# A change to a kernel

A Trainium2 kernel in raw Bass. Each change is traced through the code before it is run; then its result is given, and at the end why.

## The inputs

From the reference program:

~~~python
D_MODEL = 1024
BATCH = 1
SEQ = 512
DEPTH = 2
CTX_LEN = 256
GRID_W = 64
N_MIXERS = 2
N_CONV_LAYERS = (DEPTH + 1) // 2
N_RET_LAYERS = DEPTH // 2
CONV_WIDTH = 31
RET_HEADS = 4
RET_DK = D_MODEL // RET_HEADS
RET_DV = D_MODEL // RET_HEADS
RET_QK = RET_HEADS * RET_DK
RET_V = RET_HEADS * RET_DV
RET_IN = 2 * RET_QK + 3 * RET_V
RET_CHUNK = 128
FFN_DIM = ((8 * D_MODEL // 3 + 127) // 128) * 128
FFN_CONV_WIDTH = 3
ROPE_BASE = 10000.0
NORM_EPS = 1e-6
GN_EPS = 1e-5
kernel_name = "hybrid_conformer_retention_dit"
_drawn_inputs = setup_inputs
def setup_inputs(seed: int = 0) -> dict:
    key = jax.random.key(seed)
    ks = jax.random.split(key, 32)
    f32 = jnp.float32
    d, f = D_MODEL, FFN_DIM
    na, nb = N_CONV_LAYERS, N_RET_LAYERS
    def nrm(k, shape, scale):
        return jax.random.normal(k, shape, f32) * scale
    base_decay = jnp.asarray(np.log(-np.log(1.0 - 2.0 ** (-5.0 - np.arange(RET_HEADS)))), dtype=f32)
    return {
        "x": nrm(ks[0], (BATCH, SEQ, d), 1.0),
        "c": nrm(ks[1], (BATCH, d), 1.0),
        "ctx": nrm(ks[2], (BATCH, CTX_LEN, d), 1.0),
        "c_ctx": nrm(ks[3], (d,), 1.0),
        "ada_w": nrm(ks[4], (DEPTH, d, 6 * d), 0.5 * d ** -0.5),
        "ada_b": nrm(ks[5], (DEPTH, 6 * d), 0.01),
        "norm1_g": 1.0 + nrm(ks[6], (DEPTH, d), 0.02),
        "norm2_g": 1.0 + nrm(ks[7], (DEPTH, d), 0.02),
        "conv_pw1_w": nrm(ks[8], (na, d, 2 * d), d ** -0.5),
        "conv_pw1_b": nrm(ks[9], (na, 2 * d), 0.01),
        "conv_dw_w": nrm(ks[10], (na, CONV_WIDTH, d), CONV_WIDTH ** -0.5),
        "conv_dw_b": nrm(ks[11], (na, d), 0.01),
        "conv_ln_g": 1.0 + nrm(ks[12], (na, d), 0.02),
        "conv_ln_b": nrm(ks[13], (na, d), 0.01),
        "conv_pw2_w": nrm(ks[14], (na, d, d), d ** -0.5),
        "conv_pw2_b": nrm(ks[15], (na, d), 0.01),
        "ret_w_in": nrm(ks[16], (nb, d, RET_IN), d ** -0.5),
        "ret_w_out": nrm(ks[17], (nb, RET_V, d), RET_V ** -0.5),
        "ret_decay_f": base_decay[None, :] + nrm(ks[18], (nb, RET_HEADS), 0.01),
        "ret_decay_b": base_decay[None, :] + nrm(ks[19], (nb, RET_HEADS), 0.01),
        "ret_gn_f": 1.0 + nrm(ks[20], (nb, RET_V), 0.02),
        "ret_gn_b": 1.0 + nrm(ks[21], (nb, RET_V), 0.02),
        "ffn_w_in": nrm(ks[22], (DEPTH, d, 2 * f), d ** -0.5),
        "ffn_dw_w": nrm(ks[23], (DEPTH, FFN_CONV_WIDTH, f), FFN_CONV_WIDTH ** -0.5),
        "ffn_dw_b": nrm(ks[24], (DEPTH, f), 0.01),
        "ffn_w_out": nrm(ks[25], (DEPTH, f, d), f ** -0.5),
        "final_g": 1.0 + nrm(ks[26], (d,), 0.02),
    }
def setup_inputs(seed=0):
    import zlib
    import numpy as np
    out = dict(_drawn_inputs(seed))
    spreads = {}
    factors = {'ada_b': 2.978,
     'norm1_g': 5.068,
     'norm2_g': 6.264,
     'conv_pw1_b': 8.0,
     'conv_dw_b': 8.0,
     'conv_ln_g': 8.0,
     'conv_ln_b': 8.0,
     'conv_pw2_b': 8.0,
     'ret_gn_f': 8.0,
     'ret_gn_b': 8.0,
     'ffn_dw_b': 8.0,
     'final_g': 2.792}
    for name, (base, spread) in spreads.items():
        noise = np.random.default_rng([zlib.crc32(name.encode()), seed]).standard_normal(out[name].shape)
        drawn = base * np.exp(spread * noise) if base else spread * noise
        out[name] = __import__('jax').numpy.asarray(drawn.astype(out[name].dtype))
    for name, factor in factors.items():
        out[name] = (out[name] * factor).astype(out[name].dtype)
    return out
~~~

## The kernel

This version passes the check below. Parts that the changes do not touch are left out, as marked.

~~~python
from contextlib import ExitStack
import concourse.bass as bass
from concourse import mybir
F32 = mybir.dt.float32
F32R = mybir.dt.float32r
ALU = mybir.AluOpType
ACT = mybir.ActivationFunctionType
ds = bass.ds
P = 128
D = 1024
KT = D // P
LAT, CTX = 512, 256
# ... lines 13 to 29 left out
RING = 4
PW1, PW2 = 0, KT
FFN0 = PW2 + KT // 2
FFN_BLOCKS = FT + 4 * len(CHUNKS)
RET = FFN0 + FFN_BLOCKS
RET_OUT = RET + 5 * HEADS
# ... lines 36 to 38 left out
NORM_PARTS = [3, 3, 3, 3, 2, 2]
PARTS_BEFORE = [sum(NORM_PARTS[:n]) for n in range(7)]
# ... lines 41 to 84 left out
def backbone(nc, x, c, ctx_tok, c_ctx, ada_w, ada_b, norm1_g, norm2_g, pw1_w, pw1_b, dw_w, dw_b, ln_g, ln_b,
             pw2_w, pw2_b, ret_w_in, ret_w_out, decay_f, decay_b, gn_f, gn_b, ffn_w_in, ffn_dw_w, ffn_dw_b,
             ffn_w_out, final_g, eye, ages, tri_low, tri_up, rope_row, rope_col, token_cols, out):
    with ExitStack() as stack:
        def sb(name, shape, dt=F32, where=stack):
            return where.enter_context(nc.sbuf_tensor(name, shape, dt))
        def sem(name):
            return stack.enter_context(nc.semaphore(name))
# ... lines 93 to 115 left out
        tcol = sb("tcol", [P, 6])
# ... lines 117 to 133 left out
        with ExitStack() as ph:
# ... lines 135 to 141 left out
            decay = sb("decay", [P, 2, LAT], F32, ph)
            iota = sb("iota", [P, LAT], F32, ph)
# ... lines 144 to 155 left out
        norm_buf = [tmp[:, 0], tmp[:, 1], sq[:, 0], sq[:, 1]]
        q_dec = tmp[:, 0:2, :].rearrange("p a b -> p (a b)")[:, 0:2 * LAT].rearrange("p (a b) -> p a b", a=2)
        rot = tmp[:, 0:2, :].rearrange("p a b -> p (a b)")[:, 2 * LAT:3 * LAT]
        cosd = rstd[:, 0:LAT]
        gate = sq[:, 0:2, :].rearrange("p a b -> p (a b)")[:, 0:LT * DH].rearrange("p (a b) -> p a b", a=LT)
        gn_row = sq[:, 0:2, :].rearrange("p a b -> p (a b)")[:, LT * DH:LT * DH + 2 * DH].rearrange(
            "p (a b) -> p a b", a=2)
        kctx = scores[:, 0, 0:4 * DH].rearrange("p (d t v) -> p d t v", d=2, t=CT)
        vctx = scores[:, 1, 0:2 * DH].rearrange("p (t v) -> p t v", t=CT)
        xin = conv[:, :, :].rearrange("p a b -> p (a b)")[:, 0:6 * D].rearrange("p (t d) -> p t d", t=6)
        prow = tmp[:, :, :].rearrange("p a b -> p (a b)")[:, 0:768].rearrange("p (a b) -> p a b", b=P)
        otok = conv[:, :, :].rearrange("p a b -> p (a b)")[:, 0:LT * D].rearrange("p (t d) -> p t d", t=LT)
        ps = stack.enter_context(nc.psum_tensor("ps", [P, 8, 512], F32))
        raw_ready = [sem(f"raw_ready{r}") for r in range(RING)]
        hi_ready = sem("hi_ready")
        lo_ready = sem("lo_ready")
        unit_done = sem("unit_done")
        slot_read = [sem("slot_read0"), sem("slot_read1")]
        par_rows = sem("par_rows")
        consts_in = sem("consts_in")
        eye_in = sem("eye_in")
        ages_in = sem("ages_in")
        tokens_in = [sem("tokens_in0"), sem("tokens_in1"), sem("tokens_in2")]
        ada_first_in = [sem(f"ada_first_in{g}") for g in range(4)]
        part_done = sem("part_done")
        stat_sq = sem("stat_sq")
        stat_used = sem("stat_used")
        filled = sem("filled")
        par_T = sem("par_T")
        par_ready = sem("par_ready")
        silu_c_ready = sem("silu_c_ready")
        ada_in = [sem("ada_in0"), sem("ada_in1")]
        ada_done = sem("ada_done")
        ada_row_ready = sem("ada_row_ready")
        ada_T = sem("ada_T")
        mod_sum = sem("mod_sum")
        mod_ready = sem("mod_ready")
        xT_done = sem("xT_done")
# ... lines 194 to 207 left out
        h_lo_ready = sem("h_lo_ready")
# ... lines 209 to 224 left out
        age_ready = sem("age_ready")
# ... lines 226 to 246 left out
        def stat_bank(norm, t):
            bank = (1, 4, 5)[t] if norm < 2 else 6 + (PARTS_BEFORE[norm] + t) % 2
# ... lines 249 to 261 left out
        @block.sync
        def _(sp):
            for n, (lo, rows, src) in enumerate([
                    (0, 96, ada_b.rearrange("l (t p) -> (l t) p", p=P)),
                    (NORM1, 16, norm1_g.rearrange("l (t p) -> (l t) p", p=P)),
                    (NORM2, 16, norm2_g.rearrange("l (t p) -> (l t) p", p=P)),
                    (PW1_B, 16, pw1_b.rearrange("l (t p) -> (l t) p", p=P)),
                    (DW_B, 8, dw_b.rearrange("l (t p) -> (l t) p", p=P)),
                    (LN_G, 8, ln_g.rearrange("l (t p) -> (l t) p", p=P)),
                    (LN_B, 8, ln_b.rearrange("l (t p) -> (l t) p", p=P)),
                    (PW2_B, 8, pw2_b.rearrange("l (t p) -> (l t) p", p=P)),
                    (FFN_DW_B, 44, ffn_dw_b.rearrange("l (t p) -> (l t) p", p=P)),
                    (FINAL_G, 8, final_g.rearrange("(t p) -> t p", p=P)),
                    (C_COL, 8, c.rearrange("b (t p) -> (b t) p", p=P)),
                    (C_COL + 8, 8, c_ctx.rearrange("(t p) -> t p", p=P)),
                    (DW_W, 128, dw_w[0].rearrange("k (t p) -> (k t) p", p=P)[0:128]),
                    (DW_W + 128, 120, dw_w[0].rearrange("k (t p) -> (k t) p", p=P)[128:248]),
                    (FFN_DW_W, 66, ffn_dw_w[0].rearrange("k (t p) -> (k t) p", p=P)),
                    (FFN_DW_W + 128, 66, ffn_dw_w[1].rearrange("k (t p) -> (k t) p", p=P))]):
                r0 = lo % P
                sp.dma_start(prow[r0:r0 + rows, lo // P, :], src).then_inc(par_rows, 16)
                if n == 0:
                    sp.dma_start(ident[:], eye).then_inc(eye_in, 16)
            for dst, src in ((rrow[:], rope_row), (rcol[:], rope_col), (tcol[:], token_cols),
                             (decay_log[:, 0:HEADS], decay_f.to_broadcast([P, HEADS])),
                             (decay_log[:, HEADS:], decay_b.to_broadcast([P, HEADS]))):
                sp.dma_start(dst, src).then_inc(consts_in, 16)
            def load(unit, r, src):
                if not (isinstance(unit, int) and unit < RING):
                    sp.wait_ge(lo_ready, unit - (RING - 1))
                k = src.shape[0] // P
                sp.dma_start(w_raw[:, r, 0:k * P].rearrange("p (k n) -> p k n", n=P),
                             src.rearrange("(k p) n -> p k n", p=P)).then_inc(raw_ready[r], 16)
            def load_pairs(first, w, half, n):
                def body(i):
                    for q in range(2):
                        for h in range(2):
                            load(2 * first + 4 * i + 2 * q + h, 2 * q + h,
                                 w[:, ds(i * (2 * P) + (q * P + h * half), P)])
                if first == PW1:
                    body(0)
                with sp.Fori(1 if first == PW1 else 0, n // 2) as i:
                    body(i)
            def load_cols(first, w, n):
                with sp.Fori(0, n // 2) as i:
# ... lines 307 to 316 left out
            sp.wait_ge(ada_done, 4)
# ... lines 318 to 320 left out
            for h in range(HEADS):
                for part in range(5):
                    for u in range(2):
                        unit = 2 * (RET + 5 * h + part) + u
# ... lines 325 to 327 left out
            for t in range(2):
                for jj in range(KT // 2):
                    n = 4 * t + jj
                    sp.wait_ge(slot_read[n % 2], (S_OUT + n) // 2 + 1)
                    cols = slice(2 * jj * P, 2 * (jj + 1) * P)
                    sp.dma_start(out[0].rearrange("(t p) d -> p t d", p=P)[:, 2 * t:2 * t + 2, cols],
                                 otok[:, 2 * t:2 * t + 2, cols]).then_inc(stored, 16)
            sp.wait_ge(stored, 16 * KT)
        @block.gpsimd
        def _(pool):
            nc.gpsimd.memset(mean_of[:], 1.0 / D).then_inc(filled, 1)
            nc.gpsimd.memset(eps[:, 0:1], NORM_EPS).then_inc(filled, 1)
            nc.gpsimd.memset(eps[:, 1:2], GN_EPS).then_inc(filled, 1)
            nc.gpsimd.memset(silu_c[:], 0.0).then_inc(filled, 1)
            def load_group(layer, col, done):
                for half in range(2):
                    pool.wait_ge(ada_done, done + half)
                    rows = slice(half * D // 2, (half + 1) * D // 2)
                    pool.dma_start(ada[:, half], ada_w[layer][rows, ds(col, GROUP * P)]
                                   .rearrange("(k p) n -> p k n", p=P)).then_inc(ada_in[half], 16)
            for m in range(4):
                for half in range(2):
# ... lines 350 to 356 stand in the diff
            with pool.Fori(0, KT) as i:
                load_group(0, i * (GROUP * P) + 4 * GROUP * P, 4 * i + 7)
                load_group(1, i * (GROUP * P), 4 * i + 9)
            with pool.Fori(0, 4) as i:
                load_group(1, i * (GROUP * P) + KT * GROUP * P, 2 * i + 39)
            for h in range(HEADS):
                if h == 0:
                    pool.wait_ge(h_lo_ready, KT * PARTS_BEFORE[4])
                    for dst, src in ((iota, ages), (tlow, tri_low), (tup, tri_up)):
                        pool.dma_start(dst[:], src).then_inc(ages_in, 16)
                else:
                    pool.wait_ge(y_step, 3 * h)
                for n, g in enumerate((gn_f, gn_b)):
                    pool.dma_start(gn_row[:, n, :], g[:, h * DH:(h + 1) * DH].to_broadcast([P, DH])) \
                        .then_inc(gn_in, 16)
        @block.tensor
        def _(pe):
# ... lines 374 to 381 left out
            def unit_product(unit, r, kt, src, streams, ready=None, done=unit_done, ks=None):
                s_hi, s_lo = src
# ... lines 384 to 396 left out
            def pair_block(blk, q, s, half, src, both, ready):
                slot_free(s, half)
                for h in range(2):
# ... lines 400 to 402 left out
                    unit_product(2 * blk + h, 2 * q + h, KT, src, streams, ready)
            def sum_squares(norm, t):
                g = PARTS_BEFORE[norm] + t
# ... lines 406 to 408 left out
            def sum_tiles(norm, t, n_at, steps, src):
                for n in range(steps):
                    pe.wait_ge(stat_sq, n_at + n + 1)
                    tiles = src(n)
# ... lines 413 to 416 left out
            def full_units(unit, s, n, kt, src, both, ready, middle=None):
                def streams(u):
                    return [(slot((s + u) % 2, 0), LATS)] + ([(slot((s + u) % 2, 2)[:, 0:CTX], CTXS)] if both else [])
                for u in range(2):
                    slot_free(s + u, None)
                    unit_product(unit + u, u, kt, src, streams(u), ready, None, range(kt - 2))
                if middle is not None:
                    middle()
                for u in range(2):
                    unit_product(unit + u, u, kt, src, streams(u), ready, unit_done, range(kt - 2, kt))
                for u in range(2, n):
                    slot_free(s + u, None)
                    unit_product(unit + u, u % RING, kt, src, streams(u))
            def out_phase(blk, s, kt, src, both, ready):
                full_units(2 * blk, s, KT, kt, src, both, ready)
# ... lines 432 to 436 left out
            def by_parts(unit, s, kt, src, parts, norm):
                for t in range(parts):
                    for i in range(4):
                        n = 4 * t + i
                        part_slot_free(s, n)
                        unit_product(unit + i, i, kt, src, [(slot((s + n) % 2, n // 2 % 3)[:, 0:PART], part(t))],
# ... lines 443 to 445 left out
            def out_phase_norm(blk, s, kt, src, both, ready, norm, middle=None):
                full_units(2 * blk, s, FULL, kt, src, both, ready, middle)
                by_parts(2 * blk + FULL, s + FULL, kt, src, 3 if both else 2, norm)
# ... lines 449 to 465 left out
                    pe.wait_ge(mod_sum, m)
                for t in range(GROUP):
                    o = nc.tensor.transpose(ps[:, 7, t * P:(t + 1) * P], ada_row(m)[:, t * P:(t + 1) * P], ident[:])
                o.then_inc(ada_T, 1)
            def token_transposes(t):
                pe.wait_ge(tokens_in[t], 32)
                for jj in range(KT // 2):
                    s = S_XT + 4 * t + jj
                    slot_free(s, None)
                    for a in range(2):
                        for tt in range(2):
                            m = nc.tensor.transpose(slot(s % 2, 0)[:, a * PART + tt * P:a * PART + (tt + 1) * P],
                                                    xin[:, 2 * t + tt, (2 * jj + a) * P:(2 * jj + a + 1) * P], ident[:])
                    m.then_inc(xT_done, 1)
            def token_squares(t):
                sum_tiles(0, t, 4 * t, 4, lambda n: [first_squares(t, n)[:, a, :] for a in range(2)])
            pe.wait_ge(eye_in, 16)
            token_transposes(0)
            token_transposes(1)
            pe.wait_ge(par_rows, 16 * 16)
            for j, rows in enumerate((128, 116, 128, 120, 66, 66)):
                m = nc.tensor.transpose(ps[:, 6 + j // 4, (j % 4) * P:(j % 4) * P + rows], prow[0:rows, j, :],
                                        ident[0:rows, 0:rows])
            m.then_inc(par_T, 1)
# ... lines 490 to 498 stand in the diff
                ada_transposes(m - 1)
            ada_transposes(3)
            def conv_taps(b, p):
                n = b + S_PW1 // 2
                pe.wait_ge(slot_read[1], n)
                pe.wait_ge(diag_ready, b + 1)
                pe.wait_ge(u_lo_ready, b + 1)
                for k in range(PE_TAPS):
                    for a, u in ((diag_hi, u_hi), (diag_hi, u_lo), (diag_lo, u_hi)):
                        first, last = k == 0 and a is diag_hi and u is u_hi, k == PE_TAPS - 1 and a is diag_lo
                        mm(slot(1, 0), a[:, p, k, :], u[:, k:k + LAT], first, last)
                        m = mm(slot(1, 2)[:, 0:CTX], a[:, p, k, :], u[:, CTX_OUT + k:OUTW + k], first, last)
                m.then_inc(conv_done, 1)
            def pw1_body(i):
                for q in range(2):
                    b = 2 * i + q
                    pe.wait_ge(slot_read[0], b + S_PW1 // 2)
                    if isinstance(i, int) and b == 0:
                        for t in range(3):
                            if t == 2:
                                ada_products(4)
                            for h in range(2):
                                o = slot(0, 2)[:, h * CTX:(h + 1) * CTX] if t == 2 else slot(0, h)[:, part(t)]
                                unit_product(h, h, KT, (H_hi, H_lo), [(o, part(t))], (h_lo_ready, KT * t),
# ... lines 523 to 553 left out
            src = (H_hi, H_lo)
            for t in range(3):
                for i in range(4):
                    n = 4 * t + i
                    part_slot_free(S_PW2, n)
                    unit_product(2 * PW2 + i, i, KT, src, [(slot(n % 2, n // 2 % 3)[:, 0:PART], part(t))],
                                 (h_lo_ready, KT * (PARTS_BEFORE[1] + t)), unit_done if t == 2 else part_done)
# ... lines 561 to 564 left out
            by_parts(2 * PW2 + FULL, S_PW2 + 12, KT, src, 3, 2)
            def ffn(blk, s, layer, both):
# ... lines 567 to 570 left out
                for q, t in order:
                    if t == 0:
                        slot_free(s + q, None)
                    for h in range(2):
                        o = slot(q, 2)[:, h * CTX:(h + 1) * CTX] if t == 2 else slot(q, h)[:, part(t)]
                        unit_product(2 * blk + 2 * q + h, 2 * q + h, KT, H, [(o, part(t))],
                                     (h_lo_ready, KT * (PARTS_BEFORE[norm] + t)) if q == 0 else None,
# ... lines 578 to 615 left out
            h_at = KT * PARTS_BEFORE[3]
            for h in range(HEADS):
                blk, s = RET + 5 * h, S_RET + HEAD_USES * h
                slot_free(s, None)
                for t in range(1 if h else 2):
                    for u in range(2):
                        toks = LATS if h else part(t)
                        unit_product(2 * blk + u, (2 * blk + u) % RING, KT, H2, [(slot(0, u)[:, toks], toks)],
                                     None if h else (h_lo_ready, h_at + KT * t), unit_done if h or t else None)
# ... lines 625 to 636 left out
                if h == 0:
                    pe.wait_ge(h_lo_ready, h_at + 3 * KT)
# ... lines 639 to 694 left out
        def _(act):
            A = nc.scalar.activation
            def split_hi(unit, r):
                if isinstance(unit, int):
                    if unit >= UNITS:
                        return
                    act.wait_ge(raw_ready[r], 16 * (unit // RING + 1))
                    if unit >= RING:
                        act.wait_ge(unit_done, unit - (RING - 1))
                A(w_hi[:, r, :], w_raw[:, r, :], ACT.Copy).then_inc(hi_ready, 1)
            def split_hi_at(base, i, off):
                unit = base + off
                if isinstance(i, int):
                    return split_hi(unit + 4 * i, unit % RING)
# ... lines 709 to 721 left out
            def root(norm, t):
                act.wait_ge(sq_summed, PARTS_BEFORE[norm] + t + 1)
                A(rstd[:, part(t)], stat_bank(norm, t), ACT.Sqrt, bias=eps[:, 0:1]).then_inc(std_ready, 1)
            def norm_hi(norm, t, tiles):
                n_at = KT * (PARTS_BEFORE[norm] + t)
# ... lines 727 to 745 left out
            def ada_copy(m):
                act.wait_ge(ada_done, 2 * m + 2)
                if not isinstance(m, int) or m:
                    act.wait_ge(ada_T, m)
                A(ada_row(m), ps[:, 6, :], ACT.Copy).then_inc(ada_row_ready, 1)
            for t in range(LT):
                act.dma_start(xin[:, t, :], x[0, t * P:(t + 1) * P, :]).then_inc(tokens_in[t // 2], 16)
            for t in range(CT):
                act.dma_start(xin[:, LT + t, :], ctx_tok[0, t * P:(t + 1) * P, :]).then_inc(tokens_in[2], 16)
            act.wait_ge(filled, 4)
            act.wait_ge(par_ready, 1)
            for v in range(2):
                A(silu_c[:, :, v], par[:, C_COL + 8 * v:C_COL + 8 * v + 8], ACT.Silu).then_inc(silu_c_ready, 1)
            def token_squares(t):
                for jj in range(KT // 2):
                    s = S_XT + 4 * t + jj
                    act.wait_ge(slot_read[s % 2], s // 2 + 1)
                    if jj >= 2:
                        act.wait_ge(stat_used, 3 * t + jj - 1)
                    A(first_squares(t, jj), X[:, 2 * jj:2 * jj + 2, part(t)], ACT.Square).then_inc(stat_sq, 1)
            token_squares(0)
            token_squares(1)
            root(0, 0)
            token_squares(2)
            root(0, 1)
            ada_copy(0)
            root(0, 2)
            ada_copy(1)
            split_hi(0, 0)
            split_hi(1, 1)
            ada_copy(2)
            split_hi(2, 2)
            ada_copy(3)
            A(tap_hi[:], par[:, DW_W:DW_W + PE_TAPS * KT], ACT.Copy).then_inc(taps_split, 1)
            for t in range(3):
                norm_hi(0, t, range(KT))
            act.wait_ge(taps_split, 2)
            act.wait_ge(h_lo_ready, 3 * KT)
            def pw1_body(i):
                for q in range(2):
                    split_hi_at(2 * PW1, i, 2 * q + 3)
                    ada_copy(4 * i + (2 * q + 4))
                    split_hi_at(2 * PW1, i, 2 * q + 4)
                    act.wait_ge(unit_done, 4 * i + (2 * q + 2))
                    b = par[:, ds(2 * i + (PW1_B + KT + q), 1)]
                    A(rstd[:, LATS], bank(0, 1), ACT.Sigmoid, bias=b)
                    A(rstd[:, CTXS], bank(0, 2)[:, CTX:], ACT.Sigmoid, bias=b).then_inc(sig_ready, 1)
                    ada_copy(4 * i + (2 * q + 5))
                    for k in range(PE_TAPS):
                        A(diag_hi[:, q, k, :], ident[:], ACT.Copy, scale=tap_hi[:, ds(2 * i + (KT * k + q), 1)].bitcast(F32))
                        a = A(diag_lo[:, q, k, :], ident[:], ACT.Copy, scale=tap_lo[:, ds(2 * i + (KT * k + q), 1)])
                    a.then_inc(diag_ready, 1)
                    act.wait_ge(slot_read[0], 2 * i + (S_PW1 // 2 + q + 1))
                    if not (isinstance(i, int) and q == 0):
                        act.wait_ge(conv_done, 2 * i + q)
                    A(u_hi[:], upad[q], ACT.Copy).then_inc(u_hi_ready, 1)
# ... lines 802 to 804 left out
            ada_copy(20)
            split_hi(2 * PW2 + 3, 3)
            ada_copy(21)
# ... lines 808 to 840 left out
            def by_parts(unit, first, s, x_at, e0, parts, layer, gate_at, norm, done_at, beside, bias=False):
                for t in range(parts):
                    for i in range(4):
# ... lines 844 to 855 left out
                        if t == parts - 1 and (i < 3 or first == 0):
                            split_hi(unit + 4 + i, i)
# ... lines 858 to 870 left out
            def norm_end(unit, norm, t):
                split_hi(unit + 11, 3)
# ... lines 873 to 876 left out
            def out_phase_norm(blk, s, x_at, both, layer, gate_at, norm):
                for u in range(FULL):
                    p = u % 2
                    split_hi(2 * blk + u + 3, (u + 3) % RING)
# ... lines 881 to 885 left out
                split_hi(2 * blk + 7, 3)
# ... lines 887 to 890 left out
            def ln_steps(t, i):
                if t < 2:
                    norm_hi(1, t + 1, LN_TILES[i])
                if (t, i) in ((0, 1), (1, 1)):
                    ada_copy(22 + t)
# ... lines 896 to 898 left out
            def ffn(blk, s, layer, both, x_at):
                f = 0
                for c_no, n in enumerate(CHUNKS):
# ... lines 902 to 913 left out
                                a = A(tmp[:, q, CTXS], bank(q, 2)[:, CTX:], ACT.Identity, scale=w1, bias=b)
                            a.then_inc(g_first, 1)
                            w = TOK if both else LAT
                            act.wait_ge(g_taps, (8 if both else 4) * i + (taps_at(layer) + (4 if both else 2) * (f + q + 1)))
                            A(tmp[:, q, 0:w], tmp[:, q, 0:w], ACT.Silu).then_inc(g_silu, 1)
                            act.wait_ge(slot_read[q], i + (s // 2 + 1))
                            A(mid_hi[:, ds(2 * i + q, 1), 0:w], m32[:, q:q + 1, 0:w], ACT.Copy).then_inc(mid_hi_ready, 1)
                    if c_no == 0:
                        pairs(0)
                    with act.Fori(1 if c_no == 0 else 0, n // 2) as i:
                        pairs(i)
                    f += n
                    blk, s = blk + n, s + n
                    if c_no < len(CHUNKS) - 1:
                        out_phase(blk, s, x_at, both, layer, 40)
                    else:
                        out_phase_norm(blk, s, x_at, both, layer, 40, 3 + 2 * layer)
                    blk, s, x_at = blk + 4, s + KT, x_at + KT
            ffn(FFN0, S_FFN0, 0, True, X_FFN0)
            act.wait_ge(consts_in, 16 * 5)
            A(ngam[:], decay_log[:], ACT.Exp).then_inc(lg_step, 1)
            act.wait_ge(lg_step, 2)
            for h in range(HEADS):
                for d in range(2):
                    A(zeta[:, h, d, :], tcol[:, 2 + 2 * d:4 + 2 * d], ACT.Exp,
                      scale=lgam[:, HEADS * d + h:HEADS * d + h + 1]).then_inc(zeta_ready, 1)
            def y_parts(h):
                act.wait_ge(yT_done, h + 1)
                for f in range(2):
                    A(y_hi[:, 2 * h + f, :], ps[:, 6 + f, :], ACT.Copy).then_inc(y_hi_ready, 1)
            for h in range(HEADS):
                blk, s = RET + 5 * h, S_RET + HEAD_USES * h
                ab = slice(h, h + 1), slice(HEADS + h, HEADS + h + 1)
                u = 2 * blk
                if h:
                    split_hi(u + 3, (u + 3) % RING)
                act.wait_ge(age_ready, 2 * h + 2)
                A(decay[:, 0, :], decay[:, 0, :], ACT.Exp, scale=lgam[:, ab[0]])
                A(decay[:, 1, :], decay[:, 1, :], ACT.Exp, scale=ngam[:, ab[1]]).then_inc(decay_exp, 1)
                split_hi(u + 4, (u + 4) % RING)
                split_hi(u + 5, (u + 5) % RING)
                if h:
                    y_parts(h - 1)
                split_hi(u + 6, (u + 6) % RING)
                act.wait_ge(unit_done, 2 * (blk + 2) + 2)
                A(V[:].rearrange("p a b -> p (a b)"), ps[:, 0:2, :].rearrange("p a b -> p (a b)"), ACT.Copy)
                A(vctx.rearrange("p a b -> p (a b)"), ps[:, 2, :], ACT.Copy).then_inc(slot_read[0], 1)
                split_hi(u + 7, (u + 7) % RING)
                split_hi(u + 8, (u + 8) % RING)
                act.wait_ge(score_done, 7 * h + 1)
                A(state[:].rearrange("p d f v -> p (d f v)"), ps[:, 3:5, :].rearrange("p a b -> p (a b)"),
                  ACT.Copy).then_inc(slot_read[1], 1)
                act.wait_ge(score_read, LT * (h + 1))
                A(decay[:, 0, :], iota[:], ACT.Exp, scale=lgam[:, ab[0]], bias=lgam[:, ab[0]])
                A(decay[:, 1, :], iota[:], ACT.Exp, scale=ngam[:, ab[1]], bias=lgam512[:, ab[1]]).then_inc(decay_exp, 1)
                for d in range(2):
                    act.wait_ge(unit_done, 2 * (blk + 3 + d) + 2)
                    if 2 * h + d >= 1:
                        act.wait_ge(y_step, 3 * h + d)
                    A(gate.rearrange("p a b -> p (a b)"), ps[:, 0:2, :].rearrange("p a b -> p (a b)"), ACT.Silu) \
                        .then_inc(slot_read[0], 1)
                    if d == 0:
                        split_hi(u + 9, (u + 9) % RING)
                        split_hi(u + 10, (u + 10) % RING)
                    else:
                        split_hi(u + 11, (u + 11) % RING)
                        split_hi(u + 12, (u + 12) % RING)
# ... lines 981 to 994 left out
        def _(dve):
# ... lines 996 to 998 left out
            def split_lo(unit, r):
                if isinstance(unit, int) and unit >= UNITS:
                    return
                dve.wait_ge(hi_ready, unit + 1)
                v.tensor_tensor(w_lo[:, r, :], w_raw[:, r, :], w_hi[:, r, :].bitcast(F32), ALU.subtract) \
                    .then_inc(lo_ready, 1)
            def recip(norm, t):
                g = PARTS_BEFORE[norm] + t
# ... lines 1007 to 1016 left out
            def norm_scale(norm, t, tiles):
                for j in tiles:
                    b = norm_buf[j % 4][:, part(t)]
                    if j >= 4:
                        dve.wait_ge(h_lo_ready, KT * (PARTS_BEFORE[norm] + t) + j - 3)
# ... lines 1022 to 1028 left out
            def norm_lo(norm, t, tiles):
                for j in tiles:
                    dve.wait_ge(h_hi_ready, KT * (PARTS_BEFORE[norm] + t) + j + 1)
                    dst, b, hi = H_lo[:, j, part(t)], norm_buf[j % 4][:, part(t)], H_hi[:, j, part(t)].bitcast(F32)
                    if norm == 1:
                        o = v.tensor_tensor(dst, b, hi, ALU.subtract)
                    else:
                        o = v.scalar_tensor_tensor(dst, b, shift(norm, t, j), hi, ALU.add, ALU.subtract)
                    o.then_inc(h_lo_ready, 1)
# ... lines 1038 to 1045 left out
            def ada_sum(m, layer, g):
                dve.wait_ge(ada_T, m + 1)
                v.tensor_reduce(mod[:, layer, GROUP * g:GROUP * (g + 1), :],
                                ps[:, 7, :].rearrange("p (t j c) -> p t c j", j=4, c=32)[:, :, 0:2, :],
                                mybir.AxisListType.X, ALU.add).then_inc(mod_sum, 1)
            def modulation(m, layer, t0, t1, at):
                dve.wait_ge(mod_sum, m + 1)
                v.tensor_tensor(mod[:, layer, t0:t1, :], mod[:, layer, t0:t1, :],
                                two(par[:, ADA_B + 48 * layer + t0:ADA_B + 48 * layer + t1]), ALU.add) \
                    .then_inc(mod_ready, 1)
                at += 1
                dve.wait_ge(mod_ready, at)
                for sub, (col, g) in enumerate(((8, NORM1), (32, NORM2))):
                    if t0 <= col < t1:
                        v.scalar_tensor_tensor(gain[:, layer, sub], mod[:, layer, col:col + KT, :], 1.0,
                                               two(par[:, g + KT * layer:g + KT * (layer + 1)]), ALU.add, ALU.mult) \
                            .then_inc(mod_ready, 1)
# ... lines 1063 to 1065 left out
                    v.tensor_copy(par[:, 0:244], ps[:, 6, 0:244])
                    v.tensor_copy(par[:, 256:504], ps[:, 6, 256:504])
                    for layer in range(DEPTH):
                        o = v.tensor_copy(par[:, FFN_DW_W + P * layer:FFN_DW_W + P * layer + 66],
                                          ps[:, 7, P * layer:P * layer + 66])
                    o.then_inc(par_ready, 1)
                for jj in range(KT // 2):
                    s = S_XT + 4 * t + jj
                    dve.wait_ge(xT_done, s + 1)
                    v.tensor_copy(X[:, 2 * jj:2 * jj + 2, part(t)], bank(s % 2, 0).rearrange("p (a n) -> p a n", a=2)) \
                        .then_inc(slot_read[s % 2], 1)
            for p in range(2):
                dve.wait_ge(slot_read[p], S_PW1 // 2)
            dve.wait_ge(par_ready, 1)
            recip(0, 0)
            recip(0, 1)
            ada_sum(0, 0, 0)
            recip(0, 2)
            ada_sum(1, 0, 1)
            split_lo(0, 0)
            split_lo(1, 1)
            ada_sum(2, 0, 2)
            split_lo(2, 2)
            ada_sum(3, 0, 3)
            modulation(3, 0, 0, 16, 0)
            dve.wait_ge(taps_split, 1)
            v.tensor_tensor(tap_lo[:], par[:, DW_W:DW_W + PE_TAPS * KT], tap_hi[:].bitcast(F32), ALU.subtract) \
                .then_inc(taps_split, 1)
            dve.wait_ge(mod_ready, 2)
            for t in range(3):
                normed(0, t)
            dve.wait_ge(h_lo_ready, 3 * KT)
            for b in upad:
                for lo, hi in ((0, PAD), (PAD + LAT, CTX_PAD), (CTX_PAD + CTX, PADW)):
                    o = v.memset(b[:, lo:hi], 0.0)
            o.then_inc(padded, 1)
            def taps(b, ks):
                row = conv[:, b, 0:OUTW]
                for k in ks:
                    n = b * DVE_TAPS + k - PE_TAPS
                    w = par[:, DW_W + KT * k + b:DW_W + KT * k + b + 1]
                    if k == PE_TAPS:
                        o = v.tensor_scalar(row, upad[b % 2][:, k:k + OUTW], w, None, ALU.mult)
                    else:
                        dve.wait_ge(tap_done, n)
                        o = v.scalar_tensor_tensor(row, upad[b % 2][:, k:k + OUTW], w, row, ALU.mult, ALU.add)
                    o.then_inc(tap_done, 1)
            def merge(b):
                dve.wait_ge(conv_done, b + 1)
                dve.wait_ge(tap_done, DVE_TAPS * (b + 1))
# ... lines 1116 to 1119 left out
            for b in range(KT):
                split_lo(2 * b + 3, (2 * b + 3) % RING)
                split_lo(2 * b + 4, (2 * b + 4) % RING)
# ... lines 1123 to 1132 left out
                ada_sum(4 + 2 * b, 0, 4 + b)
# ... lines 1134 to 1137 left out
                v.tensor_tensor(u_lo[:], upad[b % 2], u_hi[:].bitcast(F32), ALU.subtract).then_inc(u_lo_ready, 1)
                ada_sum(5 + 2 * b, 1, b)
                taps(b, range(PE_TAPS + 11, TAPS))
            merge(KT - 1)
            ada_sum(20, 1, 8)
            split_lo(2 * PW2 + 3, 3)
            modulation(18, 0, 16, 48, 2)
            v.tensor_tensor(pw2_gb[:], mod[:, 0, 16:24, :], two(par[:, PW2_B:PW2_B + KT]), ALU.mult) \
                .then_inc(mod_ready, 1)
            def center(t):
                for j in range(KT):
                    last = j == KT - 1
                    mean = bank(0, 0)[:, part(t)] if t < 2 else bank(0, 2)[:, 0:PART]
                    v.tensor_tensor(conv_part(j, t), conv_part(j, t), mean, ALU.subtract) \
# ... lines 1152 to 1155 left out
            ada_sum(21, 1, 9)
# ... lines 1157 to 1178 left out
            def out_phase(blk, s, x_at, both):
                with dve.Fori(0, 2) as i:
                    for u in range(4):
                        split_lo(4 * i + (2 * blk + u + 3), (u + 3) % RING)
                        dve.wait_ge(x_updated, x_at - KT + 4 * i + (u + 1))
                        residual(s, x_at, i, u, both, ds(4 * i + u, 1))
            def by_parts(unit, first, s, x_at, e0, parts, norm, before, after):
                for t in range(parts):
                    for i in range(4):
# ... lines 1188 to 1193 left out
                        if t == parts - 1 and (i < 3 or first == 0):
                            split_lo(unit + 4 + i, i)
# ... lines 1196 to 1233 left out
            def out_phase_norm(blk, s, x_at, both, norm):
                for u in range(FULL):
                    split_lo(2 * blk + u + 3, (u + 3) % RING)
# ... lines 1237 to 1240 left out
                split_lo(2 * blk + 7, 3)
# ... lines 1242 to 1244 left out
                split_lo(2 * blk + 11, 3)
# ... lines 1246 to 1250 left out
            def ln_after(t, i):
                if t < 2:
                    norm_lo(1, t + 1, LN_TILES[i])
                if (t, i) in ((0, 2), (1, 2)):
                    ada_sum(22 + t, 1, 10 + t)
                if (t, i) == (1, 3):
                    modulation(23, 1, 0, 48, 5)
# ... lines 1258 to 1260 left out
            split_lo(2 * PW2 + 11, 3)
            norm_end(2, 2)
            def ffn(blk, s, layer, both, x_at):
# ... lines 1264 to 1266 left out
                for c_no, n in enumerate(CHUNKS):
                    def pairs(i):
                        for q in range(2):
                            if not (isinstance(i, int) and q == 0):
                                split_lo(4 * i + (2 * blk + 2 * q + 3), (2 * q + 3) % RING)
                            split_lo(4 * i + (2 * blk + 2 * q + 4), (2 * q + 4) % RING)
# ... lines 1273 to 1290 left out
                            v.tensor_tensor(mid_lo[:, ds(2 * i + q, 1), 0:w], m32[:, q:q + 1, 0:w],
                                            mid_hi[:, ds(2 * i + q, 1), 0:w].bitcast(F32), ALU.subtract) \
# ... lines 1293 to 1310 left out
            def rotate(p, dst, scale, n, frees=None):
                for f in range(2):
# ... lines 1313 to 1319 left out
                    src = bank(p, f)
                    v.scalar_tensor_tensor(grid(cosd), grid(src), scale, cs[0], ALU.mult, ALU.mult).then_inc(rot_step, 1)
                    for a in range(2):
                        to, frm = slice(64 * a, 64 * a + 64), slice(64 - 64 * a, 128 - 64 * a)
                        o = v.scalar_tensor_tensor(grid(rot, to), grid(src, frm), scale, cs[1][to], ALU.mult, ALU.mult)
                        if f == 1 and a == 1 and frees is not None:
                            o.then_inc(slot_read[p], 1)
                            dve.wait_ge(slot_read[p], frees)
                        else:
                            o.then_inc(rot_step, 1)
                            dve.wait_ge(rot_step, n_at + 2 + a)
                    v.tensor_tensor(dst[:, f, :], cosd, rot, ALU.add).then_inc(rot_step, 1)
            def y_parts(h):
                dve.wait_ge(y_hi_ready, 2 * h + 2)
                for f in range(2):
                    v.tensor_tensor(y_lo[:, 2 * h + f, :], ps[:, 6 + f, :], y_hi[:, 2 * h + f, :].bitcast(F32),
                                    ALU.subtract).then_inc(y_lo_ready, 1)
            for h in range(HEADS):
                blk, s = RET + 5 * h, S_RET + HEAD_USES * h
                u = 2 * blk
                if h:
                    split_lo(u + 3, (u + 3) % RING)
                if h == 0:
                    dve.wait_ge(ages_in, 16 * 3)
                if h:
                    dve.wait_ge(qdec_ready, 2 * h)
                v.tensor_scalar(decay[:, 0, :], iota[:], tcol[:, 0:1], 0.0, ALU.subtract, ALU.max).then_inc(age_ready, 1)
                v.tensor_scalar(decay[:, 1, :], iota[:], tcol[:, 1:2], 0.0, ALU.subtract, ALU.min).then_inc(age_ready, 1)
                split_lo(u + 4, (u + 4) % RING)
                dve.wait_ge(unit_done, 2 * blk + 2)
                if h:
                    dve.wait_ge(yT_done, h)
                rotate(0, qT, DH ** -0.5, 15 * h, s // 2 + 1)
                split_lo(u + 5, (u + 5) % RING)
                if h:
                    y_parts(h - 1)
                split_lo(u + 6, (u + 6) % RING)
                dve.wait_ge(decay_exp, 2 * h + 1)
                v.tensor_tensor(decay[:, 0, 0:P], decay[:, 0, 0:P], tup[:], ALU.mult)
                v.tensor_tensor(decay[:, 1, LAT - P:LAT], decay[:, 1, LAT - P:LAT], tlow[:], ALU.mult) \
                    .then_inc(decay_ready, 1)
                dve.wait_ge(unit_done, 2 * (blk + 1) + 2)
                if h == 0:
                    dve.wait_ge(zeta_ready, 2 * HEADS)
                rotate(1, kT, 1.0, 15 * h + 7)
                for t in range(CT):
                    for d in range(2):
                        o = v.tensor_scalar(kctx[:, d, t, :], bank(1, 2)[:, t * DH:(t + 1) * DH], zeta[:, h, d, t:t + 1],
                                            None, ALU.mult)
                o.then_inc(slot_read[1], 1)
                split_lo(u + 7, (u + 7) % RING)
                split_lo(u + 8, (u + 8) % RING)
                for j in range(LT):
# ... lines 1373 to 1378 left out
                    v.tensor_tensor(scores[:, 0, at0:at0 + LAT - j * P], b[:, j * P:], decay[:, 0, 0:LAT - j * P], ALU.mult)
                    v.tensor_tensor(scores[:, 1, at1:at1 + (j + 1) * P], b[:, 0:(j + 1) * P],
                                    decay[:, 1, LAT - (j + 1) * P:], ALU.mult).then_inc(score_read, 1)
                dve.wait_ge(decay_exp, 2 * h + 2)
                dve.wait_ge(rot_step, 15 * h + 15)
                for d, dst in enumerate((q_dec, kT[:])):
                    v.tensor_tensor(dst, qT[:], decay[:, d, :].unsqueeze(1).to_broadcast([P, 2, LAT]), ALU.mult) \
                        .then_inc(qdec_ready, 1)
                for d in range(2):
                    n = 2 * h + d
                    if d == 0:
                        split_lo(u + 9, (u + 9) % RING)
                        split_lo(u + 10, (u + 10) % RING)
                    else:
                        split_lo(u + 11, (u + 11) % RING)
                        split_lo(u + 12, (u + 12) % RING)
# ... lines 1395 to 1413 left out
                    for i in range(LT):
                        o_i = ps[:, 3 + i // 2, (i % 2) * DH:(i % 2 + 1) * DH]
                        o = v.tensor_scalar(dst[:, i, :], o_i, gn_mv[:, i, 0:1], gn_mv[:, i, 1:2], ALU.subtract, ALU.mult)
# ... lines 1417 to 1469 left out
~~~

## The check

Each version is built for the chip and then run in the instruction-level simulator with its race detector on. The run must end, and the outputs must be finite and agree with the reference within bounds. A version can fail by a data race, a semaphore race, a deadlock, NaN or inf, wrong values, a read of memory that it has not written, or a refusal by the build. The simulator fills memory that was never written with NaN and refuses most reads of bytes that still belong to an earlier tile.

## Change 1, to the kernel above

~~~diff
--- before.py
+++ after.py
@@ -350,7 +350,7 @@
                     if m == 3:
                         pool.wait_ge(ada_done, half + 1)
                     if m == 0 and half:
-                        pool.wait_ge(par_rows, 16 * 16)
+                        pool.wait_ge(par_rows, 16 * 12)
                     rows = slice(half * D // 2, (half + 1) * D // 2)
                     pool.dma_start(ada_first[m][:, half], ada_w[0][rows, m * GROUP * P:(m + 1) * GROUP * P]
                                    .rearrange("(k p) n -> p k n", p=P)).then_inc(ada_first_in[m], 16)
@@ -490,9 +490,9 @@
             pe.wait_ge(filled, 4)
             token_squares(0)
             token_transposes(2)
-            token_squares(1)
             pe.wait_ge(silu_c_ready, 2)
             ada_products(0)
+            token_squares(1)
             token_squares(2)
             for m in range(1, 4):
                 ada_products(m)
~~~

### Trace

1. The diff, hunk by hunk. Hunk 1, on the Pool queue: the wait before the second half of `ada_first[0]` falls from `par_rows >= 256` to `par_rows >= 192`. It touches semaphore `par_rows` and the transfer that raises `ada_first_in[0]`. Hunk 2, on PE: `token_squares(1)` moves from before `pe.wait_ge(silu_c_ready, 2)` to after `ada_products(0)`. It touches `stat_sq`, `stat_used`, `sq_summed`, statistics bank 4, bank 6 of the ada products, and `ada_done`.

2. Who raises `par_rows`? The sync queue runs sixteen iterations of `sp.dma_start(prow[r0:r0 + rows, lo // P, :], src).then_inc(par_rows, 16)`. Nothing waits between them; at n = 0 only the `ident` load, on `eye_in`, is slipped in. All sixteen can therefore be in flight together, and the final value is 256.

3. Does the old wait of 256 name one state? It equals the sum of all sixteen increments, so only all sixteen landing meets it. PE's own `pe.wait_ge(par_rows, 16 * 16)` before the `prow` transposes is of that kind and is unchanged.

4. Does 192 name one state? The Trainium skill's DMA page says that a DMA's engines each post their own +1, that completion is not FIFO per issuing engine, and that with DMAs sharing a semaphore a later one's early increments can fill an earlier one's count. The row counts are 96, 16, 16, 16, 8, 8, 8, 8, 44, 8, 8, 8, 128, 120, 66, 66. The engine counts differ: a 44-row piece on 11 engines, a 66-row piece on 11, the 8-row ones on 8. On HWDGE the remaining 16 − k is posted at once. So 192 can be made of pieces 0 to 11, or of parts of pieces 12 to 15 with an early piece still missing. Different increments can meet this wait.

5. Does data depend on that wait? The Pool transfer after it writes `ada_first[0][:, 1]`. If those bytes were `prow`'s, the old wait would not have protected PE's later read either, since it covered only the loading of `prow`, not the transposes. The declaration of `ada_first` is left out. On the printed lines the wait paces traffic, and no consumer of `prow` relies on it. A data fault is not shown, but the wait is still ambiguous.

6. Does any order close the ambiguity? Between the sixteen sync transfers there is no `wait_ge`, and Pool has no other wait on them before this point. By contrast the other printed DMA waits on a shared semaphore are for whole totals: `tokens_in[t]` at 32 over two loads, `ages_in` at 48, `consts_in` at 80, `stored` at `16 * KT`. Token loads are split over three semaphores for the same reason. Nothing closes this for 192.

7. Hunk 2: can PE hang? ACT runs `A(silu_c...)` before its `token_squares(0)`, so `silu_c_ready` reaches 2 once `filled` is 4 and `par_ready` is 1. PE's `par_T` and `token_transposes(2)` come before the moved code. `ada_products(0)` needs its weight loads; its body is left out. Pool's half 1 load needs only sync transfers.

8. Does ACT block PE? ACT's `token_squares(1)` waits `stat_used >= 4` at jj = 2 and 5 at jj = 3. PE raises those in its `token_squares(1)`, now one group of products later, but those products need nothing from ACT past `silu_c`. ACT stalls and then resumes. The order 0, 1, 2 of the statistic sums is kept, so counts 1 to 12 of `stat_sq` keep their meaning. `root(0, 0)` comes later on ACT, and `ada_copy(0)` after that.

9. Banks: the ada rows sit in `ps[:, 6, :]`, read by `ada_copy`. The moved sums go to bank 4. DVE's parameter copies from 6 and 7 precede `par_ready`, which precedes `silu_c_ready`, so bank 6 is free for `ada_products(0)` exactly as before. `ada_copy(0)` reads bank 6 behind `ada_done >= 2`. No new pairing appears.

10. Weighing: the PE move delays work without breaking a count. The lowered threshold is a partial count over sixteen unordered transfers sharing one semaphore, present on every schedule as an ambiguous wait. The forecast is a semaphore race at the Pool wait; the doubt is whether the detector tolerates a pacing wait that guards no data.

Verdict before the run: it fails with a semaphore race (chance of passing: 24 in 100).

### Result

The version failed with a semaphore race.

~~~text
SemaphoreRace: Pool (I-817) waits for semaphore $109 par_rows >= 192, which can be met by SP (I-52) (incremented it to 16), SP (I-54) (incremented it to 32), SP (I-55) (incremented it to 48), SP (I-56) (incremented it to 64), SP (I-57) (incremented it to 80), SP (I-58) (incremented it to 96), SP (I-59) (incremented it to 112), SP (I-60) (incremented it to 128), SP (I-61) (incremented it to 144), SP (I-62) (incremented it to 160), SP (I-63) (incremented it to 176), SP (I-64) (incremented it to 192) and also by SP (I-57) (incremented it to 80), SP (I-58) (incremented it to 96), SP (I-59) (incremented it to 112), SP (I-60) (incremented it to 128), SP (I-61) (incremented it to 144), SP (I-62) (incremented it to 160), SP (I-63) (incremented it to 176), SP (I-64) (incremented it to 192), SP (I-65) (incremented it to 208), SP (I-66) (incremented it to 224), SP (I-67) (incremented it to 240), SP
~~~

## Trying a fix

Step 4 found it: Pool I-817 waits for `par_rows >= 192`, met by I-52 and I-54 to I-64, or by a list without I-52 and I-54 to I-56 that adds I-65 to I-67 and is then cut. The early wait needs a semaphore raised only by the first twelve.

~~~diff
--- before.py
+++ after.py
@@ -173,4 +173,5 @@
         slot_read = [sem("slot_read0"), sem("slot_read1")]
         par_rows = sem("par_rows")
+        par_tail = sem("par_tail")
         consts_in = sem("consts_in")
         eye_in = sem("eye_in")
@@ -280,5 +281,5 @@
                     (FFN_DW_W + 128, 66, ffn_dw_w[1].rearrange("k (t p) -> (k t) p", p=P))]):
                 r0 = lo % P
-                sp.dma_start(prow[r0:r0 + rows, lo // P, :], src).then_inc(par_rows, 16)
+                sp.dma_start(prow[r0:r0 + rows, lo // P, :], src).then_inc(par_rows if n < 12 else par_tail, 16)
                 if n == 0:
                     sp.dma_start(ident[:], eye).then_inc(eye_in, 16)
@@ -483,5 +484,6 @@
             token_transposes(0)
             token_transposes(1)
-            pe.wait_ge(par_rows, 16 * 16)
+            pe.wait_ge(par_rows, 16 * 12)
+            pe.wait_ge(par_tail, 16 * 4)
             for j, rows in enumerate((128, 116, 128, 120, 66, 66)):
                 m = nc.tensor.transpose(ps[:, 6 + j // 4, (j % 4) * P:(j % 4) * P + rows], prow[0:rows, j, :],
~~~

The Pool wait for 192 becomes the whole total of `par_rows`, and PE still waits for all sixteen loads through 192 and 64. No partial sum remains. One more semaphore is taken, and a left-out wait for 256 on `par_rows` would hang. The first fault may also have hidden one of the moved `token_squares(1)`: `ada_done` no longer implies those sums, and the places of `first_squares` and `ada_first` are not printed. These risks look smaller than the cure. Chance of passing: 77 in 100.

The patched version passed the check.

The run confirms that `par_rows >= 192` now names one set of loads, and that `token_squares(1)` may stay after `ada_products(0)`; neither hunk was run alone, and the patched version was not run on a chip. The patch cures the ambiguity and keeps both hunks of the change. It gives up Pool's freedom to go on after any 192 of the 256 increments. The hang and the hidden fault that the forecast feared from left-out lines did not show.

## Why change 1 failed

The rule that decides the case is in the message: different increments must not be able to meet one wait. Before the change the threshold equalled the total of all the increments on the semaphore, so only one set could reach it.

By the code only the checker objects. The sixteen transfers write only `prow`, and PE still waits for all of them before its transposes. Pool's wait never ordered its load after those transposes, so it only paces traffic. Not run on a chip.

The trace in hindsight. Step 4 decided it. Step 6 has false words: "the other printed DMA waits on a shared semaphore are for whole totals". `act.wait_ge(raw_ready[r], 16 * (unit // RING + 1))` is a running count; `load`'s wait on `lo_ready` spaces out its transfers instead. Step 8's statement that PE raises `stat_used` 4 and 5 in `token_squares(1)` rested on left-out lines. Step 10's doubt is settled: the checker does not excuse a wait that guards no data. The patched version keeps the move of `token_squares(1)` and passes, so that hunk was not the fault.

To carry over. When a wait on a semaphore shared by several unordered DMAs is lowered below their full total, check whether a different subset can reach the count, even if the wait only paces traffic. An increment that the wait did not count is safe when it is ordered after the wait or after the increments that the wait counted; where neither order exists, make one or give the awaited subset its own semaphore total.
